# A change to a kernel

A Trainium2 kernel in Tile. Each change is traced through the code before it is run; then its result is given, and at the end why.

## The inputs

From the reference program:

~~~python
D_MODEL = 1024
BATCH = 1
SEQ = 2048
DEPTH = 1
D_PLE = 256
D_MIX = 2 * D_MODEL
ATT_HEADS = 16
ATT_KV_HEADS = 2
ATT_HEAD_DIM = 64
ATT_WIDTH = ATT_HEADS * ATT_HEAD_DIM
ATT_KV_WIDTH = ATT_KV_HEADS * ATT_HEAD_DIM
WINDOW = 128
BLOCK = 128
ROPE_DIM = ATT_HEAD_DIM // 4
ROPE_THETA = 500000.0
GLA_WIDTH = D_MIX - ATT_WIDTH
GLA_HEADS = 4
GLA_V_DIM = GLA_WIDTH // GLA_HEADS
GLA_K_DIM = GLA_V_DIM // 2
GLA_QK_WIDTH = GLA_HEADS * GLA_K_DIM
GLA_GATE_RANK = 16
GLA_GATE_NORMALIZER = 16.0
GLA_CHUNK = 64
EPS = 1e-6
SPLITS = (ATT_WIDTH, ATT_KV_WIDTH, ATT_KV_WIDTH,
          GLA_QK_WIDTH, GLA_QK_WIDTH, GLA_WIDTH,
          GLA_GATE_RANK,
          ATT_WIDTH, GLA_WIDTH)
D_IN_PROJ = sum(SPLITS)
kernel_name = 'hymba_swa_sink_gla_ple_block'
_first_inputs = setup_inputs
_drawn_inputs = setup_inputs
def setup_inputs(seed: int = 0) -> dict:
    key = jax.random.key(seed)
    ks = jax.random.split(key, 16)
    nrm = lambda k, shape, scale: jax.random.normal(k, shape, jnp.float32) * scale
    x = nrm(ks[0], (BATCH, SEQ, D_MODEL), 1.0)
    p = nrm(ks[1], (DEPTH, BATCH, SEQ, D_PLE), 1.0)
    positions = jnp.broadcast_to(jnp.arange(SEQ, dtype=jnp.int32), (BATCH, SEQ))
    return {
        'x': x,
        'p': p,
        'positions': positions,
        'norm_mix': 1.0 + nrm(ks[2], (DEPTH, D_MODEL), 0.02),
        'w_in': nrm(ks[3], (DEPTH, D_MODEL, D_IN_PROJ), D_MODEL ** -0.5),
        'attn_sinks': nrm(ks[4], (DEPTH, ATT_HEADS), 0.5),
        'w_gate_up': nrm(ks[5], (DEPTH, GLA_GATE_RANK, GLA_QK_WIDTH), GLA_GATE_RANK ** -0.5),
        'b_gate': nrm(ks[6], (DEPTH, GLA_QK_WIDTH), 0.1),
        'gla_norm': 1.0 + nrm(ks[7], (DEPTH, GLA_V_DIM), 0.02),
        'w_out': nrm(ks[8], (DEPTH, D_MIX, D_MODEL), D_MIX ** -0.5),
        'ple_norm': 1.0 + nrm(ks[9], (DEPTH, D_MODEL), 0.02),
        'w_ple_gate': nrm(ks[10], (DEPTH, D_MODEL, D_MODEL), D_MODEL ** -0.5),
        'w_ple_proj': nrm(ks[11], (DEPTH, D_PLE, D_MODEL), D_PLE ** -0.5),
        'final_norm': 1.0 + nrm(ks[12], (D_MODEL,), 0.02),
    }
def setup_inputs(seed=0):
    import zlib
    import numpy as np
    out = dict(_first_inputs(seed))
    spreads = {}
    factors = {'norm_mix': 3.774,
     'attn_sinks': 8.0,
     'b_gate': 3.459,
     'gla_norm': 7.882,
     'ple_norm': 8.0,
     'final_norm': 2.89}
    for name, (base, spread) in spreads.items():
        noise = np.random.default_rng([zlib.crc32(name.encode()), seed]).standard_normal(out[name].shape)
        drawn = base * np.exp(spread * noise) if base else spread * noise
        out[name] = __import__('jax').numpy.asarray(drawn.astype(out[name].dtype))
    for name, factor in factors.items():
        out[name] = (out[name] * factor).astype(out[name].dtype)
    return out
def setup_inputs(seed=0):
    import zlib
    import numpy as np
    out = dict(_drawn_inputs(seed))
    spreads = {}
    factors = {'attn_sinks': 25.338,
     'gla_norm': 8.595,
     'ple_norm': 200.0,
     'final_norm': 24.174,
     'p': 3.599,
     'w_ple_gate': 5.126,
     'w_ple_proj': 3.595}
    for name, (base, spread) in spreads.items():
        noise = np.random.default_rng([zlib.crc32(name.encode()), seed]).standard_normal(out[name].shape)
        drawn = base * np.exp(spread * noise) if base else spread * noise
        out[name] = __import__('jax').numpy.asarray(drawn.astype(out[name].dtype))
    for name, factor in factors.items():
        out[name] = (out[name] * factor).astype(out[name].dtype)
    return out
~~~

## The kernel

This version passes the check below. Parts that the changes do not touch are left out, as marked.

~~~python
import math
from contextlib import ExitStack
import numpy as np
import concourse.bass as bass
import concourse.tile as tile
from concourse import mybir
from concourse.masks import make_identity
from concourse._compat import with_exitstack
F32 = mybir.dt.float32
F32R = mybir.dt.float32r
BF16 = mybir.dt.bfloat16
I32 = mybir.dt.int32
# ... lines 13 to 16 left out
P = 128
S = 2048
D = 1024
KD = D // P
NT = S // P
HT = NT // 2
HTOK = HT * P
DPLE = 256
# ... lines 25 to 31 left out
SW = 272
@with_exitstack
def hybrid_block_kernel(
    ctx: ExitStack,
    tc: tile.TileContext,
    x, p_in, pos, norm_mix, w_in, sinks, w_gate_up, b_gate, gla_norm,
    w_out, ple_norm, w_ple_gate, w_ple_proj, final_norm, out,
):
    nc = tc.nc
    act, dve, pool, pe = nc.scalar, nc.vector, nc.gpsimd, nc.tensor
    PSUM = bass.MemoryType.PSUM
    dram = ctx.enter_context(tc.tile_pool(name="dram", bufs=1, space=bass.MemoryType.DRAM))
    yts = [dram.tile([P, 16, P], F32, name=f"yts{t}") for t in range(NT)]
    hs = [dram.tile([P, D], F32, name=f"hs{t}") for t in range(NT)]
    cp = ctx.enter_context(tc.tile_pool(name="cp", bufs=1))
    psum = ctx.enter_context(tc.tile_pool(name="psum", bufs=2, space=PSUM))
    def pt(tag, shape=(P, 512), dtype=F32, bufs=2):
        return psum.tile(list(shape), dtype, name=tag, tag=tag, bufs=bufs)
    identr = cp.tile([P, P], F32R, name="identr")
    ident = identr.bitcast(F32)
    with tc.tile_pool(name="idp", bufs=1) as idp:
# ... lines 53 to 55 left out
    def split(h, l, src, eng=None):
        act.activation(h, src, AF.Copy)
        (eng or dve).tensor_tensor(l, src, h, op=ALU.subtract)
    def rms_scale(ss, n):
        r = small.tile([P, 1], F32, name="rms", tag="rms", bufs=4)
        pool.tensor_scalar(r, ss, 1.0 / n, EPS, op0=ALU.mult, op1=ALU.add)
        pool.tensor_tensor(r, r, mhalf, op=ALU.pow)
        return r
    small = ctx.enter_context(tc.tile_pool(name="small", bufs=2))
# ... lines 65 to 67 left out
    act.activation(warm, mhalf, AF.Square)
    def gemm(ps, lhs_h, lhs_l, rhs_h, rhs_l, nk):
        for k in range(nk):
            pe.matmul(ps, lhs_h(k), rhs_h(k), start=(k == 0), stop=False)
            pe.matmul(ps, lhs_h(k), rhs_l(k), start=False, stop=False)
            pe.matmul(ps, lhs_l(k), rhs_h(k), start=False, stop=(k == nk - 1))
    p2p = {}
# ... lines 75 to 88 stand in the diff
        eng.tensor_tensor(o, i0, i1, op=ALU.add)
# ... lines 90 to 124 stand in the diff
        kvp = kvs.enter_context(tc.tile_pool(name="kvp", bufs=1, side="right"))
        rawp = p1.enter_context(tc.tile_pool(name="rawp", bufs=3))
        wps = [p1.enter_context(tc.tile_pool(name=f"wp{i}", bufs=1)) for i in range(2)]
        up = p1.enter_context(tc.tile_pool(name="up", bufs=1))
        c1 = p1.enter_context(tc.tile_pool(name="c1", bufs=1))
        wk = p1.enter_context(tc.tile_pool(name="wk", bufs=1))
        uth = up.tile([P, KD, HTOK], F32R, name="uth")
        utl = up.tile([P, KD, HTOK], F32R, name="utl")
# ... lines 133 to 137 left out
        dall = c1.tile([P, 4, NT, 2], F32, name="dall")
# ... lines 139 to 141 left out
        def w2(name, dtype=F32, shape=(P, 512)):
            return wk.tile(list(shape), dtype, name=name, tag="w2", bufs=6)
        def w4(name, dtype=F32, shape=(P, 1024)):
            return wk.tile(list(shape), dtype, name=name, tag="w4", bufs=4)
        def w1(name, dtype=F32, shape=(P, 256)):
            return wk.tile(list(shape), dtype, name=name, tag="w1", bufs=8)
# ... lines 148 to 156 left out
        csC = c1.tile([P, NT, 16], F32, name="csC")
        csS = c1.tile([P, NT, 16], F32, name="csS")
        def constants():
# ... lines 160 to 170 left out
            nc.sync.dma_start(sk, sinks.partition_broadcast(P))
            dve.tensor_scalar_mul(nsk, sk, -1.0)
            with nc.allow_non_contiguous_dma(reason="small"):
                nc.sync.dma_start(bg, b_gate.rearrange("(h p) -> p h", p=P))
            nc.sync.dma_start(gn, gla_norm.partition_broadcast(P))
# ... lines 176 to 181 left out
            for i in range(4):
                sl = slice(32 * i, 32 * i + 16)
                if i % 2 == 0:
                    act.activation(wup[sl, :], wu0[sl, :], AF.Copy)
                else:
                    act.activation(wu1[sl, :], wu0[sl, :], AF.Copy)
                    dve.tensor_tensor(wup[sl, :], wu0[sl, :], wu1[sl, :], op=ALU.subtract)
            pos_f = wk.tile([16, P], F32, name="pos_f", tag="w1", bufs=8)
            dve.tensor_copy(pos_f, pos_i)
            pp = pt("t")
            pe.transpose(pp[:, 0:16], pos_f, ident[0:16, 0:16])
            post = wk.tile([P, 16], F32, name="post", tag="w1", bufs=8)
            dve.tensor_copy(post, pp[:, 0:16])
            NF = 8
            ra_t = kvp.tile([P, 16, NT, NF], F32, name="ra_t", tag="pq", bufs=1)
            ki = w2("ki", I32, (P, NT, NF))
            if True:
# ... lines 199 to 202 left out
                dve.tensor_tensor(ang, fr, post.unsqueeze(2).broadcast_to([P, NT, NF]), op=ALU.mult)
                dve.tensor_scalar_mul(tmp, ang, 1.0 / (2 * math.pi))
# ... lines 205 to 210 left out
                dve.tensor_tensor(kl, kf, kh, op=ALU.subtract)
                c_1 = 6.28125
                c_2 = float(np.float32(round((2 * math.pi - c_1) * 2.0 ** 20) / 2.0 ** 20))
                c_3 = 2 * math.pi - c_1 - c_2
                dve.scalar_tensor_tensor(r, kh, -c_1, ang, op0=ALU.mult, op1=ALU.add)
                dve.scalar_tensor_tensor(r, kl, -c_1, r, op0=ALU.mult, op1=ALU.add)
                dve.scalar_tensor_tensor(r, kh, -c_2, r, op0=ALU.mult, op1=ALU.add)
                dve.scalar_tensor_tensor(r, kl, -c_2, r, op0=ALU.mult, op1=ALU.add)
                dve.scalar_tensor_tensor(r, kf, -c_3, r, op0=ALU.mult, op1=ALU.add)
                PI = float(np.nextafter(np.float32(math.pi), np.float32(0)))
# ... lines 221 to 224 left out
                dve.tensor_tensor(tmp, sh, sh, op=ALU.mult)
                for j in range(2):
                    dve.tensor_scalar(csC[:, :, 8 * j:8 * j + 8], tmp, -2.0, 1.0, op0=ALU.mult, op1=ALU.add)
                dve.tensor_scalar_mul(csS[:, :, 0:8], sn, -1.0)
                dve.tensor_copy(csS[:, :, 8:16], sn)
        def rope(q, nh, t):
            cb = csC[:, t, :].unsqueeze(1).broadcast_to([P, nh, 16])
            s0 = csS[:, t, 0:8].unsqueeze(1).broadcast_to([P, nh, 8])
            s1 = csS[:, t, 8:16].unsqueeze(1).broadcast_to([P, nh, 8])
            a = wk.tile([P, 4, 16], F32, name="ra", tag="ra", bufs=1)[:, 0:nh, :]
            b = wk.tile([P, 4, 16], F32, name="rb", tag="rb", bufs=1)[:, 0:nh, :]
            dve.tensor_tensor(a, q[:, :, 0:16], cb, op=ALU.mult)
            dve.tensor_tensor(b[:, :, 0:8], q[:, :, 8:16], s0, op=ALU.mult)
            dve.tensor_tensor(b[:, :, 8:16], q[:, :, 0:8], s1, op=ALU.mult)
# ... lines 239 to 259 stand in the diff
            gemm(ps[:, 0:n], lambda k: uth[:, k, ts_], lambda k: utl[:, k, ts_],
                 lambda k: w[0][:, k, c0:c0 + n], lambda k: w[1][:, k, c0:c0 + n], KD)
        def tr_gemm(ps, w, c0, q):
            ts_ = slice(q * 512, q * 512 + 512)
            gemm(ps, lambda k: w[0][:, k, c0:c0 + P], lambda k: w[1][:, k, c0:c0 + P],
                 lambda k: uth[:, k, ts_], lambda k: utl[:, k, ts_], KD)
        chains = []
        def tick():
            for c in list(chains):
                if next(c, True):
                    chains.remove(c)
        def spawn(c):
            chains.append(c)
        nm = c1.tile([P, D], F32, name="nm")
        xts = {}
        def u_load(half, lt):
            t = half * HT + lt
            if t not in xts:
                xts[t] = w4("xt")
                nc.sync.dma_start(xts[t], x[t * P:(t + 1) * P, :])
            return xts[t]
        def u_norm(half, lt):
            t = half * HT + lt
            xt = u_load(half, lt)
            junk = w2("junk", BF16, (P, 1024))
            ss = small.tile([P, 1], F32, name="ss", tag="ss", bufs=4)
            act.activation(junk, xt, AF.Square, accum_out=ss)
            rs = rms_scale(ss, D)
            xts[t] = (xt, rs)
        def u_scale(half, lt):
            xt, rs = xts[half * HT + lt]
            for sl in ((slice(0, 512), slice(512, 1024)) if half + lt == 0 else (slice(0, 1024),)):
                dve.scalar_tensor_tensor(xt[:, sl], xt[:, sl], rs, nm[:, sl], op0=ALU.mult, op1=ALU.mult)
        def u_tr(half, lt):
            xt, _ = xts.pop(half * HT + lt)
            for g in range(2):
                tp = pt("t")
                for j in range(4):
                    pe.transpose(tp[:, j * P:(j + 1) * P], xt[:, (4 * g + j) * P:(4 * g + j + 1) * P], ident)
                split(uth[:, 4 * g:4 * g + 4, lt * P:(lt + 1) * P],
                      utl[:, 4 * g:4 * g + 4, lt * P:(lt + 1) * P],
                      tp.rearrange("p (k n) -> p k n", k=4))
        vraw_prev = [None]
        def carry_kv():
            act.activation(kT[:, :, :, 0:P], kT[:, :, :, HT * P:(HT + 1) * P], AF.Copy)
            act.activation(vs[:, 0], vs[:, HT], AF.Copy)
        def section_a(half, lt, w):
            t = half * HT + lt
            ps = pt("acc")
            tok_gemm(ps, w, lt, 0, SW)
            ks = w1("ks", shape=(P, 2, 64))
            act.activation(ks, ps[:, 0:128].rearrange("p (h d) -> p h d", h=2), AF.Copy, scale=0.125)
# ... lines 312 to 315 left out
            yield
            rope(ks, 2, t)
            kst = w2("kst", F32R, (P, 2, 192))
            act.activation(kst[:, :, 0:64], ks, AF.Copy)
            pool.tensor_copy(kst[:, :, 128:192], kst[:, :, 0:64])
            dve.tensor_tensor(kst[:, :, 64:128], ks, kst[:, :, 0:64], op=ALU.subtract)
            split(vs[:, lt + 1, :, 0, :], vs[:, lt + 1, :, 1, :], vr, pool)
            if t > 0:
                dv = w1("dv", shape=(P, 2, 64))
                pool.tensor_tensor(dv, vr, vraw_prev[0], op=ALU.subtract)
# ... lines 326 to 336 left out
            tp = pt("t", dtype=F32R)
# ... lines 338 to 353 left out
        def att_tile(half, g, wq, lt, szas):
# ... lines 355 to 364 left out
            tp = pt("t", dtype=F32R)
# ... lines 366 to 397 left out
            tp = pt("t")
# ... lines 399 to 457 left out
        def v_block(wv, vt, lt):
            if lt % 4 == 0:
                vt[lt // 4] = w4("v", shape=(P, 4, 256))
            ps = pt("acc")
            tok_gemm(ps, wv, lt, 0, 256)
            act.activation(vt[lt // 4][:, lt % 4, :], ps[:, 0:256], AF.Copy)
# ... lines 464 to 467 left out
        def gla_prep(lt, qks, vt):
# ... lines 469 to 471 left out
            tp = pt("t")
            pe.transpose(tp[:, P:256], ki, ident)
            pe.matmul(tp[:, 0:P], ki, qd, start=True, stop=True)
            kt = w1("kt", F32R, (P, 2, P))
            split(kt[:, 0], kt[:, 1], tp[:, P:256])
            at = w1("at", F32R, (P, 2, P))
            atf = wk.tile([P, P], F32, name="atf", tag="atf", bufs=2)
            dve.tensor_tensor(atf, tp[:, 0:P], pmask, op=ALU.mult)
            split(at[:, 0], at[:, 1], atf, pool)
            qq = w1("qq", F32R, (P, 2, P))
            split(qq[:, 0], qq[:, 1], qd, pool)
            vv = w2("vv", F32R, (P, 2, 256))
            split(vv[:, 0], vv[:, 1], vt[lt // 4][:, l2, :])
            return kt, at, qq, vv
        def gla_tile(half, h, wz, lt, ops):
            t = half * HT + lt
            if t > 0:
                sd = w1("sd")
                dve.tensor_scalar(sd, st[:, h, :], dall[:, h, t - 1, 1:2], dall[:, h, t, 0:1],
                                  op0=ALU.mult, op1=ALU.mult)
                sh = w2("sh", F32R, (P, 2, 256))
                split(sh[:, 0], sh[:, 1], sd)
            yield
            kt, at, qq, vv = ops[lt]
            ps = pt("acc")
# ... lines 497 to 499 left out
            dve.scalar_tensor_tensor(m, m, 1.0, ps[:, 0:256], op0=ALU.add, op1=ALU.mult)
            pool.tensor_tensor(m, m, gn, op=ALU.mult)
            pk = pt("o")
# ... lines 503 to 507 left out
            po = pt("o")
# ... lines 509 to 512 left out
            ss = small.tile([P, 1], F32, name="ss", tag="ss", bufs=4)
            act.activation(y, po[:, 0:256], AF.Square, accum_out=ss)
            rs = rms_scale(ss, 256)
            dve.scalar_tensor_tensor(y, po[:, 0:256], rs, m, op0=ALU.mult, op1=ALU.mult)
            yield
            yield
            tq = pt("t")
            for j in range(2):
                pe.transpose(tq[:, j * P:(j + 1) * P], y[:, j * P:(j + 1) * P], ident)
            oy = w1("oyg", shape=(P, 2, P))
            act.activation(oy, tq[:, 0:256].rearrange("p (a n) -> p a n", a=2), AF.Copy)
            nc.sync.dma_start(yts[t][:, 8 + 2 * h:10 + 2 * h, :], oy)
        def run_chain(c):
# ... lines 526 to 531 stand in the diff
        nc.sync.dma_start(nm, norm_mix.partition_broadcast(P))
        pos_i = wk.tile([16, P], I32, name="pos_i", tag="w1", bufs=8)
        nc.sync.dma_start(pos_i, pos.rearrange("(t p) -> t p", p=P))
        u_load(0, 1)
# ... lines 536 to 542 left out
        u_scale(0, 2)
        u_tr(0, 1)
        def qk_weights(i):
            return load_w([(C_GQ + 128 * i, 128), (C_GK + 128 * i, 128)])
# ... lines 547 to 552 stand in the diff
                if half + s_ + 3 < HT:
                    u_norm(half, half + s_ + 3)
                    u_scale(half, half + s_ + 3)
                if half + s_ + 2 < HT:
                    u_tr(half, half + s_ + 2)
                if s_ < HT:
                    a = section_a(half, s_, wA)
                    next(a)
                    if half == 0 and s_ == 0:
                        constants()
                    tick()
                    spawn(a)
                if s_ == HT - 1:
                    wqk = qk_weights(0)
                if s_ == HT:
                    gla_gates(half, 0, 0, gates)
                if s_ >= LAG:
                    v_block(wv, vt, s_ - LAG)
                    tick()
            for i in range(4):
                if i > 0:
# ... lines 574 to 576 left out
                    for lt in range(HT):
                        if lt == 4:
                            gla_gates(half, i, 0, gates)
                        v_block(wv, vt, lt)
# ... lines 581 to 591 stand in the diff
                    for j in range(2):
                        qk_block(wqk, qks, gates, sub, j)
                        tick()
                qk_sub(0)
# ... lines 596 to 621 left out
                            za_block(wz, szas, j // 2, j % 2)
                            tick()
                        else:
                            run_chain(att_tile(half, g, wq, j, szas))
# ... lines 626 to 727 stand in the diff
                for j in range(2):
                    y = x2("y")
                    nc.sync.dma_start(y, yts[t + i][:, KD * ps_ + 4 * j:KD * ps_ + 4 * j + 4, :])
                    A.append(y)
            return A
        def load_x(ps_, t):
# ... lines 734 to 755 stand in the diff
                    act.activation(q[2 * i + n], q[2 * i + n], AF.Copy, scale=rs)
# ... lines 757 to 763 stand in the diff
                        dve.tensor_tensor(o, tp.rearrange("p (k n) -> p k n", k=4),
                                          pn[:, 4 * n:4 * n + 4].unsqueeze(2).broadcast_to([P, 4, P]), op=ALU.mult)
                        nc.sync.dma_start(hts[t + i][:, 4 * n:4 * n + 4, :], o)
            return transposes
        def load_h(t):
            A = []
            for i in range(2):
                for n in range(2):
                    y = x2("hT")
                    nc.sync.dma_start(y, hts[t + i][:, 4 * n:4 * n + 4, :])
# ... lines 774 to 793 stand in the diff
                split(pT[:, 0], pT[:, 1], tp[:, 0:256].rearrange("p (k n) -> p k n", k=2))
                pTs.append(pT)
            return pTs
        def proj(pT, pp=None):
# ... lines 798 to 912 stand in the diff
    import concourse.bacc as _bacc
    import concourse.tile as _tile
    from concourse import mybir as _mybir
    from concourse.bass_utils import run_bass_kernel_spmd as _run
    shapes = {"x": (S, D), "p": (S, DPLE), "positions": (S,), "norm_mix": (D,), "w_in": (D, DIN),
              "attn_sinks": (16,), "w_gate_up": (16, 512), "b_gate": (512,), "gla_norm": (256,),
              "w_out": (2 * D, D), "ple_norm": (D,), "w_ple_gate": (D, D), "w_ple_proj": (DPLE, D),
              "final_norm": (D,)}
    nc = _bacc.Bacc("TRN2", target_bir_lowering=False, num_devices=1)
    arrays, args = {}, []
    for name in _INS:
        a = np.ascontiguousarray(inputs[name]).reshape(shapes[name])
        arrays[f"in_{name}"] = a
        args.append(nc.dram_tensor(f"in_{name}", a.shape, _mybir.dt.from_np(a.dtype), kind="ExternalInput").ap())
    args.append(nc.dram_tensor("out_0", (S, D), _mybir.dt.float32, kind="ExternalOutput").ap())
# ... lines 928 to 930 left out
    return np.asarray(r.results[0]["out_0"]).reshape(1, S, D)
~~~

## The check

Each version is built for the chip and then run in the instruction-level simulator with its race detector on. The run must end, and the outputs must be finite and agree with the reference within bounds. A version can fail by a data race, a semaphore race, a deadlock, NaN or inf, wrong values, a read of memory that it has not written, or a refusal by the build. The simulator fills memory that was never written with NaN and refuses most reads of bytes that still belong to an earlier tile. Tile gives a tile its slot at its first write; tiles of one tag take their slots in the order in which the code first writes them, while other ready work may be reordered; a deadlock over slots is found when the kernel is built.

## Change 1, to the kernel above

~~~diff
--- before.py
+++ after.py
@@ -75,14 +75,11 @@
     NS = [slice(0, 512), slice(512, 1024)]
     hts = [dram.tile([P, KD, P], F32, name=f"hts{t}") for t in range(NT)]
     hp = [dram.tile([P, D], F32, name=f"hp{t}") for t in range(NT)]
-    def x4(name, shape=(P, D), dtype=F32, left=False):
-        if left:
-            return p2p["xpl"].tile(list(shape), dtype, name=name, tag="x4l", bufs=2)
-        return p2p["xpr"].tile(list(shape), dtype, name=name, tag="x4r", bufs=3)
+    tds = [dram.tile([P, 7, 2, 4, 512], F32, name=f"td{i}") for i in range(3)]
     def x2(name, shape=(P, 4, P), dtype=F32):
-        return p2p["xpb"].tile(list(shape), dtype, name=name, tag="x2", bufs=24)
-    def f2(name, shape=(P, 512), dtype=F32):
-        return p2p["fp"].tile(list(shape), dtype, name=name, tag="f2", bufs=8)
+        return p2p["xpb"].tile(list(shape), dtype, name=name, tag="x2", bufs=17)
+    def x2b(name, shape=(P, 512), dtype=F32):
+        return p2p["xpb"].tile(list(shape), dtype, name=name, tag="x2b", bufs=10)
     def diff(eng, o, i0, i1):
         eng.tensor_tensor(o, i0, i1, op=ALU.subtract)
     def add(eng, o, i0, i1):
@@ -90,35 +87,14 @@
     pn = small.tile([P, KD], F32, name="pn", tag="pn", bufs=1)
     with nc.allow_non_contiguous_dma(reason="small"):
         nc.sync.dma_start(pn, ple_norm.rearrange("(k p) -> p k", p=P))
-    def t_prep(src, k, out):
-        first = k == 0
-        raw = []
-        for kk in (k, k + 4):
-            r = x4("raw2", left=k % 2 == 1)
-            nc.sync.dma_start(r, src[kk * P:(kk + 1) * P, :])
-            raw.append(r)
-        r0, r1 = raw
-        pool_ = p2p["tpr" if first else "tpb"]
-        th, tl = [pool_.tile([P, 7, 512], F32R, name=f"t{c}", tag="T", bufs=2 if first else 6) for c in "hl"]
-        tm = x4("tm", (P, 2, 512))
-        out.append((th, tl))
-        yield
-        diff(dve, tm[:, 0], r0[:, NS[1]], r0[:, NS[0]])
-        split(th[:, 0], tl[:, 0], r0[:, NS[0]], dve)
-        yield
-        split(th[:, 1:3], tl[:, 1:3], r1.rearrange("p (a n) -> p a n", a=2), pool)
-        yield
-        split(th[:, 4], tl[:, 4], tm[:, 0], dve)
-        diff(dve, tm[:, 1], r1[:, NS[1]], tm[:, 0])
-        yield
-        split(th[:, 5], tl[:, 5], tm[:, 1], dve)
-        diff(dve, tm[:, 0], r1[:, NS[0]], tm[:, 1])
-        yield
-        diff(dve, tm[:, 1], r1[:, NS[1]], r0[:, NS[1]])
-        split(th[:, 6], tl[:, 6], tm[:, 1], pool)
-        yield
-        split(th[:, 3], tl[:, 3], tm[:, 0], pool)
-        yield
+    ORDER = (0, 4, 1, 6, 5, 2, 3)
+    srcs = [w_out[0:D, :], w_out[D:2 * D, :], w_ple_gate]
+    def load_T(ps_, which, T):
+        for i in which:
+            T[i] = p2p["tpr" if i in ORDER[:2] else "tpb"].tile(
+                [P, 2, 4, 512], F32R, name=f"T{i}", tag="T", bufs=2 if i in ORDER[:2] else 5)
+            for k in range(4):
+                nc.sync.dma_start(T[i][:, :, k, :].bitcast(F32), tds[ps_][:, i, :, k, :])
     p2r = ctx.enter_context(ExitStack())
     with ExitStack() as p1:
         kvs = p1.enter_context(ExitStack())
@@ -239,21 +215,34 @@
             dve.tensor_tensor(q[:, :, 0:16], a, b, op=ALU.add)
         w_v = w_in.rearrange("(k p) c -> p k c", p=P)
         slot = [0]
+        wds = {}
         def load_w(cols, fast=False):
             n = sum(c[1] for c in cols)
             wp = wps[slot[0] % 2]
             slot[0] += 1
             wh = wp.tile([P, KD, SW], F32R, name="wh", tag="wh")
             wl = wp.tile([P, KD, SW], F32R, name="wl", tag="wl")
+            key = tuple(cols)
+            saved = wds.get(key)
+            if saved is None:
+                wds[key] = dram.tile([P, 2, KD, n], F32, name=f"wd{len(wds)}")
             for k0 in range(0, KD, 2):
+                ks_ = slice(k0, k0 + 2)
+                if saved is not None:
+                    nc.sync.dma_start(wh[:, ks_, 0:n].bitcast(F32), saved[:, 0, ks_, :])
+                    nc.sync.dma_start(wl[:, ks_, 0:n].bitcast(F32), saved[:, 1, ks_, :])
+                    continue
                 raw = rawp.tile([P, 2, SW], F32, name="raw", tag="raw")
                 o = 0
                 for c0, m in cols:
-                    nc.sync.dma_start(raw[:, :, o:o + m], w_v[:, k0:k0 + 2, c0:c0 + m])
+                    nc.sync.dma_start(raw[:, :, o:o + m], w_v[:, ks_, c0:c0 + m])
                     o += m
-                act.activation(wh[:, k0:k0 + 2, 0:n], raw[:, :, 0:n], AF.Copy)
+                act.activation(wh[:, ks_, 0:n], raw[:, :, 0:n], AF.Copy)
                 eng = dve if fast and k0 % 4 == 0 else pool
-                eng.tensor_tensor(wl[:, k0:k0 + 2, 0:n], raw[:, :, 0:n], wh[:, k0:k0 + 2, 0:n], op=ALU.subtract)
+                eng.tensor_tensor(wl[:, ks_, 0:n], raw[:, :, 0:n], wh[:, ks_, 0:n], op=ALU.subtract)
+            if saved is None:
+                for i, part in enumerate((wh, wl)):
+                    nc.sync.dma_start(wds[key][:, i], part[:, :, 0:n].bitcast(F32))
             return wh, wl
         def tok_gemm(ps, w, lt, c0, n):
             ts_ = slice(lt * P, lt * P + P)
@@ -526,6 +515,35 @@
             next(c)
             tick()
             spawn(c)
+        def right_operands():
+            units = [(ps_, k, c) for ps_ in range(3) for k in range(4) for c in range(4)]
+            def piece(name, dtype=F32):
+                return rawp.tile([P, 2 * SW], dtype, name=name, tag="raw")[:, 0:512].rearrange("p (b n) -> p b n", b=4)
+            def load(ps_, k, c):
+                r = piece("rb")
+                for i, (kk, a) in enumerate(((0, 1), (0, 0), (1, 0), (1, 1))):
+                    nc.sync.dma_start(r[:, i], srcs[ps_][(k + 4 * kk) * P:(k + 4 * kk + 1) * P,
+                                                         512 * a + c * P:512 * a + c * P + P])
+                return r
+            r = load(*units[0])
+            yield
+            for n, (ps_, k, c) in enumerate(units):
+                tm = piece("tm")
+                diff(dve, tm[:, 1], r[:, 0], r[:, 1])
+                diff(dve, tm[:, 2], r[:, 3], tm[:, 1])
+                diff(dve, tm[:, 0], r[:, 2], tm[:, 2])
+                diff(dve, tm[:, 3], r[:, 3], r[:, 0])
+                for src, i0, m in ((r[:, 1:4], 0, 3), (tm, 3, 4)):
+                    h = piece("th", F32R)[:, 0:m]
+                    act.activation(h, src, AF.Copy)
+                    pool.tensor_tensor(src.bitcast(F32R), src, h, op=ALU.subtract)
+                    for j, part in enumerate((h.bitcast(F32), src)):
+                        nc.sync.dma_start(tds[ps_][:, i0:i0 + m, j, k, c * P:(c + 1) * P], part)
+                    if i0 == 0:
+                        yield
+                if n + 1 < len(units):
+                    r = load(*units[n + 1])
+                yield
         A_COLS = [(C_AK, 256), (C_GL, 16)]
         LAG = 1
         u_load(0, 0)
@@ -547,6 +565,7 @@
         for half in range(2):
             if half > 0:
                 carry_kv()
+                spawn(right_operands())
             wv = load_w([(C_GV, 256)])
             vt, gates = {}, {}
             for s_ in range(HT + LAG):
@@ -581,11 +600,9 @@
                         tick()
                 if half == 1 and i == 3:
                     kvs.close()
-                    for name in ("tpr", "xpr"):
-                        p2p[name] = p2r.enter_context(
-                            tc.tile_pool(name=name, bufs=1, side="right", reuse_waits="tile"))
-                    T0 = []
-                    spawn(t_prep(w_out[0:D, :], 0, T0))
+                    p2p["tpr"] = p2r.enter_context(tc.tile_pool(name="tpr", bufs=1, side="right", reuse_waits="tile"))
+                    T = [None] * 7
+                    load_T(0, ORDER[:2], T)
                 wz = load_w([(C_ZG + 256 * i, 256)])
                 qks = {}
                 def qk_sub(sub):
@@ -626,102 +643,52 @@
         while chains:
             tick()
     with ExitStack() as p2:
-        for name in ("xpl", "xpb", "tpb", "fp", "fs"):
+        for name in ("xpb", "tpb", "fs"):
             p2p[name] = p2.enter_context(tc.tile_pool(name=name, bufs=1, reuse_waits="tile"))
         fs = p2p["fs"]
-        def combos(A, gs=(0, 1)):
-            C = [[None] * 7 for _ in gs]
-            B = [[a[:, 2 * g:2 * g + 2, :] for a in A] for g in gs]
-            ss = [fs.tile([P, 2, P], F32, name="s", tag="fs", bufs=2) for g in gs]
-            def operand(i, j, src, eng):
-                C[j][i] = x2(f"c{i}", (P, 2, 2, P), F32R)
-                split(C[j][i][:, 0], C[j][i][:, 1], src, eng)
-            for step in range(7):
-                for j, s in enumerate(ss):
-                    a11, a12, a21, a22 = B[j]
-                    if step == 0:
-                        operand(0, j, a11, dve)
-                        add(dve, s, a21, a22)
-                        diff(pool, a21, a11, a21)
-                    elif step == 1:
-                        operand(1, j, a12, pool)
-                    elif step == 2:
-                        operand(4, j, s, dve)
-                        diff(dve, s, s, a11)
-                    elif step == 3:
-                        operand(5, j, s, dve)
-                    elif step == 4:
-                        diff(dve, s, a12, s)
-                        operand(2, j, s, dve)
-                    elif step == 5:
-                        operand(6, j, a21, pool)
+        load_T(0, ORDER[2:], T)
+        def combos(As):
+            Cs = [[None] * 7 for _ in As]
+            ss = [x2("s1") for _ in As]
+            for i in ORDER:
+                for C, (a11, a12, a21, a22), s_ in zip(Cs, As, ss):
+                    if i == 4:
+                        add(dve, s_, a21, a22)
+                    elif i == 6:
+                        diff(dve, a21, a11, a21)
+                    elif i == 5:
+                        diff(dve, s_, s_, a11)
+                    elif i == 2:
+                        diff(dve, s_, a12, s_)
+                    src = {0: a11, 4: s_, 1: a12, 6: a21, 5: s_, 2: s_, 3: a22}[i]
+                    C[i] = p2p["xpb"].tile([P, 2, 4, P], F32R, name=f"c{i}", tag="c", bufs=8)
+                    split(C[i][:, 0], C[i][:, 1], src)
+            return Cs
+        def prod(ps, C, T, i, sl=slice(0, 512), first=True):
+            t, c = T[i], C[i]
+            more = not first
+            for k in range(4):
+                pe.matmul(ps, c[:, 0, k, :], t[:, 0, k, sl], start=(first and k == 0), stop=False, skip_group_check=more)
+                pe.matmul(ps, c[:, 0, k, :], t[:, 1, k, sl], start=False, stop=False, skip_group_check=more)
+                pe.matmul(ps, c[:, 1, k, :], t[:, 0, k, sl], start=False, stop=(k == 3), skip_group_check=more)
+        def products(Cs, T, after, last=None):
+            banks = [{} for _ in Cs]
+            two = len(Cs) > 1
+            for i in ORDER:
+                if i == 6 and two:
+                    sw = psum.tile([P, 2, 512], F32, name="sw", tag="s", bufs=1)
+                for n, C in enumerate(Cs):
+                    if i == 3 and last:
+                        last(n, C)
+                        continue
+                    below = {1: 0, 2: 4, 3: 6}.get(i)
+                    if below is None:
+                        ps = sw[:, n] if i == 6 and two else pt("acc" if i in (0, 6) or two and i == 5 else "o")
                     else:
-                        operand(3, j, a22, pool)
-            return C
-        def prod(ps, C, T, i, k, sl=slice(0, 512)):
-            th, tl = T[k]
-            c = C[k // 2][i]
-            j = k % 2
-            pe.matmul(ps, c[:, 0, j, :], th[:, i, sl], start=(k == 0), stop=False)
-            pe.matmul(ps, c[:, 0, j, :], tl[:, i, sl], start=False, stop=False)
-            pe.matmul(ps, c[:, 1, j, :], th[:, i, sl], start=False, stop=(k == 3))
-        def products(C, T, q, wide, fresh, hook=None, halves=False):
-            q11, q12, q21, q22 = q
-            order = (0, 1, 5, 4, 2, 6, 3) if fresh else (0, 5, 6, 4, 1, 2, 3)
-            if wide:
-                sw = psum.tile([P, 2, 512], F32, name="sw", tag="s", bufs=1)
-                bank = [pt("acc"), pt("acc"), pt("o"), pt("o"), sw[:, 0], sw[:, 1], pt("t")]
-                bank = dict(zip(order, bank))
-                for k in range(4):
-                    for i in order if k == 3 else (0, 1, 4, 5, 2, 6, 3):
-                        prod(bank[i], C, T, i, k)
-                def get(i):
-                    return bank[i]
-            else:
-                def get(i):
-                    ps = pt(("acc", "o")[order.index(i) % 2])
-                    for k in range(4):
-                        prod(ps, C, T, i, k)
-                    return ps
-            if fresh:
-                act.activation(q11, get(0), AF.Copy)
-                ps = get(1)
-                add(dve, q21, q11, get(5))
-                add(dve, q11, q11, ps)
-                add(dve, q22, q21, get(4))
-                hook(0)
-                add(dve, q12, q22, get(2))
-                hook(1)
-                ps = get(6)
-                add(dve, q22, q22, ps)
-                add(dve, q21, q21, ps)
-                hook(2)
-                if halves:
-                    for sl, tag in ((slice(0, 256), "acc"), (slice(256, 512), "o")):
-                        ps = pt(tag)
-                        for k in range(4):
-                            prod(ps[:, 0:256], C, T, 3, k, sl)
-                        add(dve, q21[:, sl], q21[:, sl], ps[:, 0:256])
-                else:
-                    add(dve, q21, q21, get(3))
-                hook(3)
-                return
-            p1, u, v = f2("p1"), f2("u"), f2("v")
-            act.activation(p1, get(0), AF.Copy)
-            add(pool, q11, q11, p1)
-            add(dve, u, p1, get(5))
-            add(pool, q12, q12, u)
-            add(dve, v, u, get(6))
-            add(pool, q22, q22, v)
-            add(pool, q21, q21, v)
-            if hook:
-                hook()
-            ps = get(4)
-            add(dve, q12, q12, ps)
-            add(dve, q22, q22, ps)
-            add(dve, q11, q11, get(1))
-            add(dve, q12, q12, get(2))
-            add(dve, q21, q21, get(3))
+                        ps = banks[n][below]
+                    prod(ps, C, T, i, first=below is None)
+                    banks[n][i] = ps
+                    after(i, n, ps)
         def load_y(ps_, t):
             A = []
             for i in range(2):
@@ -734,22 +701,46 @@
             q = []
             for i in range(2):
                 for ns in NS:
-                    xt = x2("xt2", (P, 512))
+                    xt = x2b("xt2")
                     nc.sync.dma_start(xt, hp[t + i][:, ns] if ps_ else x[(t + i) * P:(t + i + 1) * P, ns])
                     q.append(xt)
             return q
-        def out_pair(ps_, t, C, q, T, wide, hook):
-            products(C, T, q, wide, False, hook)
-            for i in range(2):
-                for n in range(2):
-                    nc.sync.dma_start((hs if ps_ else hp)[t + i][:, NS[n]], q[2 * i + n])
+        def out_block(ps_, prs, Cs, qs, T, posts):
+            us = [x2("u", (P, 512)) for _ in prs]
+            dst = (hp, hs)[ps_]
+            def store(n, i, j):
+                nc.sync.dma_start(dst[2 * prs[n] + i][:, NS[j]], qs[n][2 * i + j])
+            def after(i, n, ps):
+                q11, q12, q21, q22 = qs[n]
+                u = us[n]
+                if i == 0:
+                    act.activation(u, ps, AF.Copy)
+                elif i in (4, 6):
+                    add(dve, q22, q22, ps)
+                elif i == 1:
+                    add(dve, q11, q11, ps)
+                    store(n, 0, 0)
+                elif i == 5:
+                    add(dve, u, u, ps)
+                    add(dve, q12, q12, u)
+                    add(dve, q22, q22, u)
+                    store(n, 1, 1)
+                    add(dve, q21, q21, u)
+                elif i == 2:
+                    add(dve, q12, q12, ps)
+                    store(n, 0, 1)
+                elif i == 3:
+                    add(dve, q21, q21, ps)
+                    store(n, 1, 0)
+                if i in (1, 6) and n == 0 and posts:
+                    posts.pop(0)()
+            products(Cs, T, after)
         def norm_pair(t, q):
-            hT = [f2("hTo", (P, 4, P)) for _ in q]
             for i in range(2):
                 ss = small.tile([P, 2], F32, name="ssh", tag="ssh", bufs=4)
                 for n in range(2):
-                    act.activation(hT[2 * i + n].rearrange("p k n -> p (k n)"), q[2 * i + n], AF.Square,
-                                   accum_out=ss[:, n:n + 1])
+                    junk = fs.tile([P, 512], BF16, name="junk", tag="junk", bufs=1)
+                    act.activation(junk, q[2 * i + n], AF.Square, accum_out=ss[:, n:n + 1])
                 pool.tensor_tensor(ss[:, 0:1], ss[:, 0:1], ss[:, 1:2], op=ALU.add)
                 rs = rms_scale(ss[:, 0:1], D)
                 for n in range(2):
@@ -757,7 +748,7 @@
             def transposes():
                 for i in range(2):
                     for n in range(2):
-                        o = hT[2 * i + n]
+                        o = x2("hTo", (P, 4, P))
                         tp = pt("t")
                         for j in range(4):
                             pe.transpose(tp[:, j * P:(j + 1) * P], q[2 * i + n][:, j * P:(j + 1) * P], ident)
@@ -774,20 +765,18 @@
                     A.append(y)
             return A
         def load_r(t):
-            pTs = load_p(t)
             hr = []
-            for i in range(2):
-                for ns in NS:
-                    h = x2("hr", (P, 512))
-                    nc.sync.dma_start(h, hs[t + i][:, ns])
-                    hr.append(h)
-            return hr, pTs
+            for ns in NS:
+                h = x2("hr", (P, 512))
+                nc.sync.dma_start(h, hs[t][:, ns])
+                hr.append(h)
+            return hr
         def load_p(t):
             pi = x2("pi", (P, 2, DPLE))
             nc.sync.dma_start(pi, p_in[t * P:(t + 2) * P, :].rearrange("(i p) c -> p i c", p=P))
             pTs = []
             for i in range(2):
-                pT = fs.tile([P, 2, 2, P], F32R, name="pT", tag="pT", bufs=3)
+                pT = fs.tile([P, 2, 2, P], F32R, name="pT", tag="pT", bufs=2)
                 tp = pt("t")
                 for j in range(2):
                     pe.transpose(tp[:, j * P:(j + 1) * P], pi[:, i, j * P:(j + 1) * P], ident)
@@ -798,115 +787,143 @@
             if pp is None:
                 pp = psum.tile([P, 2, 512], F32, name="pp", tag="s", bufs=1)
                 pp = [pp[:, 0], pp[:, 1]]
-            for ps, ns in zip(pp, NS):
+            for n, ps in enumerate(pp):
                 for k in range(2):
-                    pe.matmul(ps, pT[:, 0, k, :], wq_[k][0][:, ns], start=(k == 0), stop=False)
-                    pe.matmul(ps, pT[:, 0, k, :], wq_[k][1][:, ns], start=False, stop=False)
-                    pe.matmul(ps, pT[:, 1, k, :], wq_[k][0][:, ns], start=False, stop=(k == 1))
+                    pe.matmul(ps, pT[:, 0, k, :], wq_[k][n][0], start=(k == 0), stop=False)
+                    pe.matmul(ps, pT[:, 0, k, :], wq_[k][n][1], start=False, stop=False)
+                    pe.matmul(ps, pT[:, 1, k, :], wq_[k][n][0], start=False, stop=(k == 1))
             return pp
-        def gate_pair(t, C, hr, pTs, T, wide, fn, post):
-            q = [f2(f"q{i}") for i in range(4)]
-            last = t + 2 == NT
-            pps = {}
-            sums = [small.tile([P, 3], F32, name="s2", tag="s2", bufs=4) for _ in range(2)]
-            def gated(i, n, sl=slice(0, 512), c=None):
-                o = q[2 * i + n][:, sl]
-                c = n if c is None else c
+        def gate_block(prs, Cs, T, posts):
+            two = len(prs) > 1
+            last = prs[-1] == NP - 1
+            qs = [[x2(f"q{i}", (P, 512)) for i in range(4)] for _ in prs]
+            hrs, pTs = {}, {}
+            def gated(n, i, j, pps, sums, sl=slice(0, 512), c=None):
+                o = qs[n][2 * i + j][:, sl]
+                c = j if c is None else c
                 act.activation(o, o, AF.Sigmoid)
-                dve.tensor_tensor(o, o, pps[i][n][:, sl], op=ALU.mult)
-                add(dve if last else pool, o, o, hr[2 * i + n][:, sl])
+                dve.tensor_tensor(o, o, pps[j][:, sl], op=ALU.mult)
+                add(dve if last else pool, o, o, hrs[n, i][j][:, sl])
                 junk = fs.tile([P, 512], BF16, name="junk", tag="junk", bufs=1)
-                act.activation(junk[:, sl], o, AF.Square, accum_out=sums[i][:, c:c + 1])
-            def finish(i):
-                s2 = sums[i]
+                act.activation(junk[:, sl], o, AF.Square, accum_out=sums[:, c:c + 1])
+            def finish(n, i, s2):
                 add(dve, s2[:, 0:1], s2[:, 0:1], s2[:, 1:2])
                 if i and last:
                     add(dve, s2[:, 0:1], s2[:, 0:1], s2[:, 2:3])
                 rs2 = rms_scale(s2[:, 0:1], D)
-                for n, ns in enumerate(NS):
-                    o = q[2 * i + n]
+                t = 2 * prs[n] + i
+                for j, ns in enumerate(NS):
+                    o = qs[n][2 * i + j]
                     if last and not i:
                         act.activation(o, o, AF.Copy, scale=rs2)
-                        pool.tensor_tensor(o, o, fn[:, ns], op=ALU.mult)
+                        pool.tensor_tensor(o, o, fn[j], op=ALU.mult)
                     else:
-                        dve.scalar_tensor_tensor(o, o, rs2, fn[:, ns], op0=ALU.mult, op1=ALU.mult)
-                    nc.sync.dma_start(out[(t + i) * P:(t + i + 1) * P, ns], o)
-            def hook(step):
-                if step == 0:
-                    if post:
-                        post()
-                    pps[0] = proj(pTs[0])
+                        dve.scalar_tensor_tensor(o, o, rs2, fn[j], op0=ALU.mult, op1=ALU.mult)
+                    nc.sync.dma_start(out[t * P:(t + 1) * P, ns], o)
+            def sums():
+                return small.tile([P, 3], F32, name="s2", tag="s2", bufs=4)
+            def banks():
+                return [pt("t"), pt("t")] if two else None
+            def after(i, n, ps):
+                q11, q12, q21, q22 = qs[n]
+                if i == 0:
+                    act.activation(q21, ps, AF.Copy)
+                elif i == 4:
+                    act.activation(q22, ps, AF.Copy)
+                elif i == 1:
+                    act.activation(q11, ps, AF.Copy)
+                elif i == 6:
+                    add(dve, q22, q22, ps)
+                elif i == 5:
+                    add(dve, q21, q21, ps)
+                    add(dve, q22, q22, q21)
+                elif i == 2:
+                    add(dve, q12, q21, ps)
+                    s2 = sums()
+                    pps = proj(pTs[n][0], banks())
+                    gated(n, 0, 0, pps, s2)
+                    gated(n, 0, 1, pps, s2)
                     if last:
-                        pps[1] = proj(pTs[1], [pt("t"), pt("t")])
-                elif step == 1:
-                    gated(0, 0)
-                    gated(0, 1)
-                    if not last:
-                        finish(0)
-                elif step == 2:
-                    if last:
-                        gated(1, 1)
-                elif last:
-                    gated(1, 0, slice(0, 256))
-                    gated(1, 0, slice(256, 512), 2)
-                    finish(0)
-                    finish(1)
-                else:
-                    pps[1] = proj(pTs[1])
-                    gated(1, 1)
-                    gated(1, 0)
-                    finish(1)
-            products(C, T, q, wide, True, hook, last)
+                        state["s"] = s2
+                        state["p"] = proj(pTs[n][1], [pt("t"), pt("t")])
+                        state["s1"] = sums()
+                        gated(n, 1, 1, state["p"], state["s1"])
+                    else:
+                        finish(n, 0, s2)
+                elif i == 3:
+                    add(dve, q21, q21, ps)
+                    s2 = sums()
+                    pps = proj(pTs[n][1], banks())
+                    gated(n, 1, 1, pps, s2)
+                    gated(n, 1, 0, pps, s2)
+                    finish(n, 1, s2)
+                if i in (1, 6) and n == 0 and posts:
+                    posts.pop(0)()
+                    if not posts and two:
+                        load_wq()
+                if i == (5 if two else 6):
+                    pTs[n] = load_p(2 * prs[n])
+                    hrs[n, 0] = load_r(2 * prs[n])
+                    if not two:
+                        hrs[n, 1] = load_r(2 * prs[n] + 1)
+                if i == 2 and two:
+                    hrs[n, 1] = load_r(2 * prs[n] + 1)
+            state = {}
+            def halves(n, C):
+                q21 = qs[n][2]
+                b6 = state["b6"]
+                add(dve, q21, q21, b6)
+                for sl, tag in ((slice(0, 256), "acc"), (slice(256, 512), "o")):
+                    ps = pt(tag)
+                    prod(ps[:, 0:256], C, T, 3, sl)
+                    add(dve, q21[:, sl], q21[:, sl], ps[:, 0:256])
+                gated(n, 1, 0, state["p"], state["s1"], slice(0, 256))
+                gated(n, 1, 0, state["p"], state["s1"], slice(256, 512), 2)
+                finish(n, 0, state["s"])
+                finish(n, 1, state["s1"])
+            def after_last(i, n, ps):
+                if i == 6:
+                    state["b6"] = ps
+                after(i, n, ps)
+            products(Cs, T, after_last if last else after, halves if last else None)
         NP = NT // 2
-        srcs = [w_out[0:D, :], w_out[D:2 * D, :], w_ple_gate]
-        def drain(g):
-            for _ in g:
-                pass
-        def turn(src, A, T):
-            if not T:
-                drain(t_prep(src, 0, T))
-            C = combos(A, (0,))
-            drain(t_prep(src, 1, T))
-            drain(t_prep(src, 2, T))
-            C += combos(A, (1,))
-            drain(t_prep(src, 3, T))
-            return T, C
-        T, C = turn(srcs[0], load_y(0, 0), T0)
-        q = load_x(0, 0)
-        post = None
-        for ps_ in range(2):
-            for pr in range(NP):
-                if pr < NP - 1:
-                    A = load_y(ps_, 2 * pr + 2)
-                    Cn = combos(A) if pr < NP - 2 else combos(A, (0,)) + combos(A, (1,))
-                    qn = load_x(ps_, 2 * pr + 2)
-                elif ps_ == 0:
-                    Tn, Cn = turn(srcs[1], load_y(1, 0), [])
-                    qn = load_x(1, 0)
-                else:
-                    Tn, Cn = turn(srcs[2], load_h(0), [])
-                out_pair(ps_, 2 * pr, C, q, T, pr in (0, NP - 1), post)
-                post = norm_pair(2 * pr, q) if ps_ else None
-                C, q = Cn, qn
-            T = Tn
-        rest = load_r(0)
-        fn = x4("fn", left=True)
-        nc.sync.dma_start(fn, final_norm.partition_broadcast(P))
-        wq_ = []
-        for k in range(2):
-            hl = [x4(f"wp{c}", dtype=F32R, left=(k == 0 and c == "h")) for c in "hl"]
-            for ns in NS:
-                raw = x2("raw3", (P, 512))
-                nc.sync.dma_start(raw, w_ple_proj[k * P:(k + 1) * P, ns])
-                split(hl[0][:, ns], hl[1][:, ns], raw, dve)
-            wq_.append(hl)
-        for pr in range(NP):
-            if pr < NP - 1:
-                Cn = combos(load_h(2 * pr + 2))
-                rn = load_r(2 * pr + 2)
-            gate_pair(2 * pr, C, *rest, T, pr == 0, fn, post)
-            post = None
-            C, rest = Cn, rn
+        wq_, fn = [], []
+        def load_wq():
+            for n, ns in enumerate(NS):
+                fn.append(x2b(f"fn{n}"))
+                nc.sync.dma_start(fn[n], final_norm[ns].partition_broadcast(P))
+            for k in range(2):
+                wq_.append([])
+                for ns in NS:
+                    hl = [x2b(f"wp{c}", dtype=F32R) for c in "hl"]
+                    raw = x2("raw3", (P, 512))
+                    nc.sync.dma_start(raw, w_ple_proj[k * P:(k + 1) * P, ns])
+                    split(hl[0], hl[1], raw, dve)
+                    wq_[k].append(hl)
+        pairs = [(0, 1), (2,), (3,), (4,), (5,), (6, 7)]
+        blocks = [(ps_, prs) for ps_ in range(2) for prs in pairs]
+        blocks += [(2, (0, 1))] + [(2, (pr,)) for pr in range(2, NP)]
+        def left(ps_, prs):
+            return combos([load_h(2 * pr) if ps_ == 2 else load_y(ps_, 2 * pr) for pr in prs])
+        def residual(ps_, prs):
+            return [load_x(ps_, 2 * pr) for pr in prs] if ps_ < 2 else None
+        Cs, qs = left(*blocks[0]), residual(*blocks[0])
+        posts = []
+        for n, (ps_, prs) in enumerate(blocks):
+            Tn = T
+            if n + 1 < len(blocks):
+                nxt = blocks[n + 1]
+                if nxt[0] > ps_:
+                    Tn = [None] * 7
+                    load_T(nxt[0], ORDER, Tn)
+                Csn, qsn = left(*nxt), residual(*nxt)
+            if ps_ < 2:
+                out_block(ps_, prs, Cs, qs, T, posts)
+            else:
+                gate_block(prs, Cs, T, posts)
+            if ps_ == 1:
+                posts = [norm_pair(2 * pr, q) for pr, q in zip(prs, qs)]
+            Cs, qs, T = Csn, qsn, Tn
 _INS = ["x", "p", "positions", "norm_mix", "w_in", "attn_sinks", "w_gate_up", "b_gate", "gla_norm",
         "w_out", "ple_norm", "w_ple_gate", "w_ple_proj", "final_norm"]
 def kernel(**inputs):
~~~

### Trace

1. The hunks in order.
 - Helpers: `x4`, `f2` and `t_prep` go. DRAM `tds`, `x2` (17 bufs), `x2b` (10 bufs) and `load_T` (tag `T`, 2 right + 5 left) arrive.
 - `load_w`: split weights are saved in DRAM `wds` and reloaded.
 - `right_operands`: a chain on tag `raw` (3 bufs) that fills `tds`. It is spawned in half 1.
 - Half 1, i == 3: pool `tpr` and the first two `T` tiles.
 - Phase 2: `combos` (tag `c`, 8 bufs), `prod`/`products` (banks `acc`, `o`, `s` reused through `below`), `out_block`, `norm_pair`.
 - `load_r`, `load_p` (tag `pT` from 3 bufs to 2), `proj`, `gate_block`, `load_wq`, and the block loop with pairs `(0, 1)` and `(6, 7)` run together.

2. Space. New phase 2 pools per partition: T 7*16384 = 114688; x2 17*2048 = 34816; x2b 20480; c 8*4096 = 32768; fs 2*2048 + 1024 = 5120. The sum is 207872. The old set was T 2*14336 + 6*14336 = 114688; x4 5*4096 = 20480; x2 49152; f2 16384; fs 2048 + 6144 + 1024 = 9216, summing to 209920. The new set is 2048 bytes smaller, and the right side falls from 40960 to 32768. No growth closes this.

3. `load_w`. Is `saved` read before it is written? `wds[key]` is made when the key is new, and `nc.sync.dma_start(wds[key][:, i], part[:, :, 0:n].bitcast(F32))` fills both parts in that same call. A later call with the same column list reads them. Shapes are [P, 8, n] on both sides. Closed.

4. `right_operands` algebra. `r[:,0..3]` is B12, B11, B21, B22. Indices 0..2 store B11, B21, B22. `tm[1]` = B12-B11 (index 4), `tm[2]` = B22-that (5), `tm[0]` = B21-that (3), `tm[3]` = B22-B12 (6). These match the removed `t_prep`. All four differences precede the in-place `pool.tensor_tensor(src.bitcast(F32R), src, h, ...)`, and no operand is PSUM, which GpSimd cannot access.
 Slots of `raw`: at the mid-unit yield only `tm` still has later uses; at the end yield only the next `r` does. A `load_w` between ticks can therefore use the other two slots. Closed.

5. Is `tds[0]` full when `load_T(0, ORDER[:2], T)` runs? Pass 0 takes 1 + 16*2 = 33 ticks. In half 1 the `s_` loop gives 8 + 8 = 16. The `v_block` loops of i = 1, 2, 3 precede `kvs.close()` and give 24, so at least 40 are visible. Any remainder would be drained by `while chains: tick()` before phase 2. Closed.

6. Product algebra. `below = {1: 0, 2: 4, 3: 6}` adds P1 onto P0, P2 onto P4 and P3 onto P6.
 `out_block`: q11 gets P0+P1; q22 gets P4+P6+P0+P5; q12 gets P0+P5+P4+P2; q21 gets P0+P5+P6+P3. These are the old sums. `gate_block` agrees, and in the last block `halves` adds `b6` and then P3.
 Does a second group in one bank clear bits? Each bank tile, or slice `sw[:, n]`, is 2 KiB wide, and continuing groups use `start=(first and k == 0)`, which is False. The Trainium skill's PSUM page says a matmul without `first_mm` adds where the bit is set, and that a synchronised read in mid-group is allowed. Closed.

7. Slots of `x2` at the worst `out_block` joint, (0,(6,7)) followed by (1,(0,1)): 10 + 10 + 2 `u` tiles exceed 17. The first eight `c` tiles of the current block let `a11` and `a21` go (4 slots). Products 0 and 4 need no `u` slot for their matmuls, since they write `acc` and `o`. They free four `c` slots, so C5 and C2 are written and `a12` and `s1` go. What stays is 2 `a22` + 10 + 2 = 14, below 17. No cycle there.

8. `x2b`: 8 + 4 residuals on 10 slots. Tiles 11 and 12 wait for stores of the current block, which do not depend on them. Closed.

9. `gate_block` with `prs = (0, 1)`, so `two` is True. `products` runs i outside and n inside, so at i = 5 the line `if i == (5 if two else 6): pTs[n] = load_p(2 * prs[n])` runs for n = 0 and then for n = 1, both before any i = 2 work.
 `load_p` makes two `pT` tiles per call: `fs.tile([P, 2, 2, P], F32R, name="pT", tag="pT", bufs=2)`. Write order: pT(0,0), pT(0,1), pT(1,0), pT(1,1). Two slots hold only the first two. Does pT(0,0) get free while pT(1,0) waits?

10. The last readers of pT(0,0) are the matmuls of `pps = proj(pTs[n][0], banks())` at i = 2, n = 0. There `banks()` is `[pt("t"), pt("t")]`, and tag `t` has 2 bufs.
 Order in tag `t`: the two transpose tiles for n = 0, then tp(1,0) and tp(1,1) from the second `load_p`, then the two `pps` tiles.
 - tp(0,0) and tp(0,1) are split into pT(0,0) and pT(0,1) and released.
 - tp(1,0) and tp(1,1) are written by their transposes and take both `t` slots.
 - tp(1,0) is released only by `split(pT[:, 0], pT[:, 1], tp[...])`, which is the first write of pT(1,0). That needs the slot of pT(0,0).
 - pT(0,0) is released only after `proj` writes into `pps`, whose first bank needs the slot of tp(1,0) or tp(1,1).
 - tp(1,1) waits for pT(1,1), which needs both pT(1,0) placed and a slot back.

11. Can reordering break the ring? Tiles of one tag are first written in code order, so `pps` cannot be placed before tp(1,0) and tp(1,1), nor pT(1,1) before pT(1,0). pT(0,1) is last read at i = 3, n = 0, through another `banks()` pair still later in tag `t`, so it offers no earlier release. The ring holds on every schedule: pT(1,0) → pT(0,0) → `pps` → tp(1,0) → pT(1,0).

12. Remaining places. Single blocks call `load_p` at i = 6 for one pair only, so two `pT` tiles suffice, and `proj` uses tag `s`. The last block puts its second projection in `t`, after both transpose tiles have been split. `load_wq` runs at i = 6 of block (2,(0,1)) after the second of two posts, before `wq_` is read at i = 2. `hts`, `hp` and `hs` are stored before their loads in code order.

13. Weighing. The algebra, space and DRAM hand-offs close. The slot ring in block (2,(0,1)) is certain, and Tile allocates slots when the kernel is built, so the build should stop there with a deadlock over the tags `pT` and `t`.

Verdict before the run: it deadlocks (chance of passing: 4 in 100).

### Result

The version deadlocked.

~~~text
DeadlockException: Deadlock detected!
Tile t_20725 (needed by I-20727, InstMatmult from kernel.py::792) is waiting for a slot of tag 't' (without tag= or offset=, a tile's tag is its name) of pool 'psum' (bufs=2); all of that tag's slots are held by t_20696, t_20702.
Tile pT_20695 (needed by I-20699, InstActivation from kernel.py::57) is waiting for a slot of tag 'pT' (without tag= or offset=, a tile's tag is its name) of pool 'fs' (bufs=2); all of that tag's slots are held by pT_20662, pT_20668.
Tile hT_20905 (needed by I-20906, InstDMACopy from kernel.py::764) is waiting for a slot of tag 'x2' of pool 'xpb' (bufs=17); all of that tag's slots are held by hT_20903, hr_20674, hr_20676, hr_20707, hr_20709, hr_20757, hr_20759, hr_20807, hr_20809, q0_20436, q0_20440, q1_20437, q1_20441, q2_20438, q2_20442, q3_20439, q3_20443.
Tile acc_21161 (needed by I-21162, InstMatmult from kernel.py::671) is waiting for a slot of tag 'acc' (without tag= or offset=, a tile's tag is its name) of pool 'psum' (bufs=2); all of that tag's slots are held by acc_20941, acc_20982.
If the tiles on a line above must be live at the same time, raise bufs= for their tag or give some of them another tag.
  line 945, in kernel: with _tile.TileContext(nc, schedule_with_timeline_sim=True) as tc:
~~~

## Trying a fix

Steps 9 to 11 found it: `pT_20695` is pT(1,0), `pT_20662` and `pT_20668` are pT(0,0) and pT(0,1), `t_20696` and `t_20702` are tp(1,0) and tp(1,1), `t_20725` is the first `pps` bank. A third `pT` slot, cut by the change, is what is missing.

~~~diff
--- before.py
+++ after.py
@@ -777,5 +777,5 @@
             pTs = []
             for i in range(2):
-                pT = fs.tile([P, 2, 2, P], F32R, name="pT", tag="pT", bufs=2)
+                pT = fs.tile([P, 2, 2, P], F32R, name="pT", tag="pT", bufs=3)
                 tp = pt("t")
                 for j in range(2):
~~~

With three slots pT(1,0) is written and tp(1,0) goes. The first `pps` bank takes that slot, its `gated` multiply frees it for the second bank, and pT(0,0) then goes to pT(1,1), even while tp(1,1) holds the other `t` slot. The `x2` and `acc` waits follow from the same ring. Space becomes 209920, exactly the old total; four slots would exceed it. The narrow passage through one `t` slot is the main risk. Chance of passing: 84 in 100.

The patched version passed the check.

The run confirms that a third `pT` slot suffices for the build and the whole check; the patched version was not run on a chip. The patch cures the fault for the check. It gives up the 2048 bytes that the change saved, and pT(1,1) still waits for the first projection. The run does not show which `t` slot each `pps` bank took, so that passage of the forecast rests on the code.

## Why change 1 failed

The deciding rule is Tile's: slots of one tag are filled in code order, and a cycle over slots is found at the build. In the old kernel `proj` normally took its banks from tag `s`, so a transpose tile whose `split` waited for a `pT` slot could not block it; only the last pair's second projection used `t`. `banks()` removed that separation for blocks of two pairs.

On a chip. The build stops while the instructions are being ordered, so no program exists and nothing reaches a chip.

The trace in hindsight. Steps 9 to 11 decided it, and they hold.

Step 8 is false: "8 + 4 residuals on 10 slots. Tiles 11 and 12 wait". That misses the joint of (0, (6, 7)) with (1, (0, 1)), where both blocks have two pairs: 8 + 8 = 16 residuals, so tiles 11 to 16 wait. Nor do tiles 11 and 12 wait for stores alone in pass 1: `norm_pair` and its transposes, which run from `posts` in the next block, still read the residuals. The patched version leaves `x2b` as it was and passes, so this count was no fault.

Step 7 also picks the wrong worst joint for `x2`. The joint of (1, (6, 7)) with (2, (0, 1)) makes the same 22 tiles and four `hTo` tiles more, from the post of block (1, (5,)). The patched version keeps `x2` at 17 slots and passes, so that miscount was no fault either.

The sums of step 2 recount correctly to 207872 and 209920; the third `pT` slot brings the new sum to the old one. Step 5 counts ticks only from printed lines and calls its 40 a lower bound.

To carry over. When a change cuts the slots of a tag, or makes more of its tiles before their readers in code order, count those tiles against the slots. If they exceed the slots, check whether a reader that must free a slot itself needs a slot, of this tag or another, that the waiting work already holds.
